# A change to a kernel

A Trainium2 kernel in Tile. Each change is traced through the code before it is run; then its result is given, and at the end why.

## The inputs

From the reference program:

~~~python
D_MODEL = 1024
BATCH = 1
SEQ = 512
DEPTH = 2
N_EVEN = (DEPTH + 1) // 2
N_ODD = DEPTH // 2
HEAD_DIM = 64
ATT_HEADS = D_MODEL // (2 * HEAD_DIM)
ATT_WIDTH = ATT_HEADS * HEAD_DIM
ROPE_DIM = HEAD_DIM // 4
ROPE_THETA = 500000.0
DILATED_BRANCHES = ((128, 1), (512, 4), (2048, 16))
ATT_BLOCK = 128
NEG_INF = -1e30
SSM_WIDTH = D_MODEL - ATT_WIDTH
SSM_GROUP = 16
SSM_GROUPS = SSM_WIDTH // SSM_GROUP
SSM_STATE = 64
EVEN_IN = 3 * ATT_WIDTH + SSM_WIDTH
LRU_WIDTH = D_MODEL
LRU_BLOCKS = 4
LRU_BLOCK_DIM = LRU_WIDTH // LRU_BLOCKS
CONV_WIDTH = 4
RG_C = 8.0
FFN_HIDDEN = -(-8 * D_MODEL // (3 * 256)) * 256
NORM_EPS = 1e-6
kernel_name = 'hybrid_dilated_attn_s5_rglru_block'
~~~

The reference program's inputs, by name, type and shape:

~~~text
x: float32 [1, 512, 1024]
positions: int32 [1, 512]
norm_mix_pre: float32 [2, 1024]
norm_mix_post: float32 [2, 1024]
norm_ffn_pre: float32 [2, 1024]
norm_ffn_post: float32 [2, 1024]
ev_w_in: float32 [1, 1024, 2048]
ev_w_out: float32 [1, 1024, 1024]
s5_a_re: float32 [1, 32, 64]
s5_a_im: float32 [1, 32, 64]
s5_log_dt: float32 [1, 32]
s5_b_re: float32 [1, 32, 64, 16]
s5_b_im: float32 [1, 32, 64, 16]
s5_c_re: float32 [1, 32, 16, 64]
s5_c_im: float32 [1, 32, 16, 64]
s5_d: float32 [1, 32, 16]
s5_w_glu: float32 [1, 512, 512]
od_w_in: float32 [1, 1024, 2048]
od_w_out: float32 [1, 1024, 1024]
rg_conv_w: float32 [1, 4, 1024]
rg_conv_b: float32 [1, 1024]
rg_w_r: float32 [1, 4, 256, 256]
rg_b_r: float32 [1, 1024]
rg_w_i: float32 [1, 4, 256, 256]
rg_b_i: float32 [1, 1024]
rg_lam: float32 [1, 1024]
ffn_w_gate: float32 [2, 1024, 2816]
ffn_w_up: float32 [2, 1024, 2816]
ffn_w_down: float32 [2, 2816, 1024]
~~~

## The kernel

This version passes the check below. Parts that the changes do not touch are left out, as marked.

~~~python
import heapq
import math
from contextlib import ExitStack
import numpy as np
import concourse.bass as bass
import concourse.tile as tile
from concourse import mybir
from concourse._compat import with_exitstack
F32 = mybir.dt.float32
F32R = mybir.dt.float32r
I32 = mybir.dt.int32
AF = mybir.ActivationFunctionType
ALU = mybir.AluOpType
PSUM = bass.MemoryType.PSUM
DRAM = bass.MemoryType.DRAM
P = 128
S = 512
D = 1024
NF = D // P
NT = S // P
HID = 2816
NH = HID // P
HEADS = 8
HD = 64
RH = 8
EPS = 1e-6
SG = 32
SP = 64
CH = 16
TC = 8
NK = S // TC
MAGIC = 12582912.0
S5_FIRST = 8000.0
S5_STEP = 9000.0
EV_TAIL = 4
EXTRA = 10
NORM_CS = (1400.0, 3000.0)
NORM_BC = (1500.0, 3000.0)
NORM_F = 1000.0
NDVE = 1
AT_D = 2
GLU_G = 11
GLU_P = 15
TURN = (12000.0, 12000.0)
# ... lines 45 to 48 left out
XSQ = 0
LOAD_B = 0.0
GELU_A = 0.7978845608028654
GELU_B = 0.044715
def _split_const(v, bits):
    m, e = math.frexp(v)
    return math.ldexp(math.floor(math.ldexp(m, bits)), e - bits)
TWO_PI = 2.0 * math.pi
# ... lines 57 to 59 left out
PI_F = float(np.nextafter(np.float32(math.pi), np.float32(0)))
C_ID = 0
C_BIAS = C_ID + P
C_JR = C_BIAS + 512
C_FREQ = C_JR + 9
C_EYE16 = C_FREQ + RH
C_N = C_EYE16 + CH
# ... lines 67 to 89 left out
):
    nc = tc.nc
    dve, act, pool = nc.vector, nc.scalar, nc.gpsimd
    sb = ctx.enter_context(tc.tile_pool(name="sb", bufs=1))
    psum = ctx.enter_context(tc.tile_pool(name="psum", bufs=1, space=PSUM))
    dr = ctx.enter_context(tc.tile_pool(name="dr", bufs=1, space=DRAM))
    def dump(name, ap):
        if dbg is not None and name in dbg:
            nc.sync.dma_start(dbg[name], ap)
    sets = {}
    def share(**kw):
        for k, v in kw.items():
            sets[k] = list(v)
    def bank(name, use="main"):
        q = sets[use]
        q.append(q.pop(0))
        return psum.tile([P, 512], F32, tag=f"bank{q[-1]}", name=name)
    def side(name):
        return bank(name, "side")
# ... lines 109 to 112 left out
    def start(gen, delay=0.0):
        heapq.heappush(steps, (clock[0] + delay, seq[0], gen))
        seq[0] += 1
    def step_one():
        due, _, gen = heapq.heappop(steps)
        clock[0] = max(clock[0], due)
        try:
            start(gen, next(gen))
        except StopIteration:
            pass
    def tick():
        while steps and steps[0][0] <= clock[0]:
            step_one()
    def drain():
        while steps:
            step_one()
    in_order = [False]
    pe_order = [False]
    ready = set()
    def seq_of(ins):
        if in_order[0]:
            tc.keep_in_program_order(ins)
    class Products:
        def matmul(self, o, lhsT, rhs, start, stop, **kw):
            self.pin(nc.tensor.matmul(o, lhsT=lhsT, rhs=rhs, start=start, stop=stop, **kw))
            n = 1
            for s in rhs.shape[1:]:
                n *= s
            clock[0] += max(n, 128) * 4 / 2.4 if rhs.dtype == F32 else n / 2.4
        def pin(self, ins):
            if in_order[0] or pe_order[0]:
                tc.keep_in_program_order(ins)
        def transpose(self, o, i, ident):
            self.pin(nc.tensor.transpose(o, i, ident))
            clock[0] += P * 2 / 2.4
    pe = Products()
    HT = S // 2
    HS = [slice(0, HT), slice(HT, S)]
    places = [(sb, f"w{i}") for i in range(22)]
    retired = set()
    def place(nm, dtype, base=None):
        p = next(p for p in places if base is None or p[0] is base)
        places.remove(p)
        return p[0].tile([P, S], dtype, tag=p[1], name=nm), p
    def give(ps):
        places.extend(p for p in ps if p not in retired)
    def shaped(t, n):
        return t.rearrange("p (k n) -> p k n", n=n)
    class Raw:
        def __init__(self, nk, n, nm, src=None, base=None):
            self.n, self.step = n, S // n
            self.parts, self.places = [], []
            for i in range(0, nk, self.step):
                t, p = place(f"wraw_{nm}_{i}", F32, base)
                self.parts.append(shaped(t, n))
                self.places.append(p)
                if src is not None:
                    nc.sync.dma_start(self.parts[-1], src[:, i:i + self.step])
        def free(self):
            give(self.places)
    class Chunk:
        def __init__(self, raw, nm, alloc=None, view=None, base=None, eng=None):
            n, self.step = raw.n, raw.step
            eng = eng or dve
            self.places, self.parts = [], []
            for i, src in enumerate(raw.parts):
                pair = []
                for q in ("hi", "lo"):
                    if alloc is not None:
                        t = alloc(f"w{q}_{nm}_{i}")
                    else:
                        t, p = place(f"w{q}_{nm}_{i}", F32R, base)
                        self.places.append(p)
# ... lines 186 to 188 left out
                if view is None:
                    act.activation(hi, src, AF.Copy)
                    eng.tensor_tensor(lo, src, hi.bitcast(F32), op=ALU.subtract)
                else:
                    for j in range(self.step):
                        r = src[:, j].rearrange("p (q g c) -> p q g c", g=8, c=CH)
# ... lines 195 to 197 left out
        def __call__(self, k):
            hi, lo = self.parts[k // self.step]
            return hi[:, k % self.step], lo[:, k % self.step]
        def free(self):
            give(self.places)
    def wchunk(src, nk, n, nm, **kw):
        return Chunk(Raw(nk, n, nm, src), nm, **kw)
    def wcols(w, c0, nk, nm, **kw):
        return wchunk(w[:, c0:c0 + P].rearrange("(k p) n -> p k n", p=P), nk, P, nm, **kw)
    def wrows(w, k0, nk, c0, nm, **kw):
        return wchunk(w[k0 * P:(k0 + nk) * P, c0:c0 + 512].rearrange("(k p) n -> p k n", p=P), nk, 512, nm, **kw)
    def wrows_cg(w, k0, nk, c0, nm, **kw):
        raw = Raw(nk, 512, nm)
        for k in range(nk):
            nc.sync.dma_start(raw.parts[k][:, 0], w[(k0 + k) * P:(k0 + k + 1) * P, c0:c0 + 512].rearrange(
                "(g c) n -> c g n", c=CH))
        return Chunk(raw, nm, **kw)
    def mm3(o, a, bhi, blo, first, last, **kw):
        ahi, alo = a
        pe.matmul(o, lhsT=ahi, rhs=bhi, start=first, stop=False, **kw)
        pe.matmul(o, lhsT=ahi, rhs=blo, start=False, stop=False, **kw)
        pe.matmul(o, lhsT=alo, rhs=bhi, start=False, stop=last, **kw)
        tick()
    cst = sb.tile([P, C_N], F32, name="cst")
    nc.sync.dma_start(cst[:, 0:P], consts[:, 0:P])
    tab_cm = tc.tile_pool(name="s5tab", bufs=1)
    tabp = tab_cm.__enter__()
    first_cm = tc.tile_pool(name="first", bufs=1)
    fp = first_cm.__enter__()
    xtok = [fp.tile([P, D], F32, name=f"xtok{t}") for t in range(NT)]
    vecs = [fp.tile([SP, P], F32, name=f"vec{i}") for i in range(2)]
    def load_x(t, h):
        s = slice(h * 512, h * 512 + 512)
        nc.sync.dma_start(xtok[t][:, s], x[0, t * P:(t + 1) * P, s])
    vcol = {}
    def load_vecs(i, lst):
        row = 0
        for nm, ap in lst:
            f = ap.flatten_outer_dims() if len(ap.shape) > 2 else ap
            n = int(np.prod(ap.shape)) // P
            pool.dma_start(vecs[i][row:row + n, :], f.rearrange("a (b c) -> (a b) c", c=P))
            vcol[nm] = i * SP + row
            row += n
        assert row == SP
    def s5_first():
        rows = fp.tile([SG, 4, SP], F32, name="s5rows")
        dt = fp.tile([P, SG], F32, name="s5dt0")
        nc.scalar.dma_start(dt, s5_log_dt.partition_broadcast(P))
        for i in range(2):
            nc.scalar.dma_start(rows[:, i, :], s5_a_re[0])
            nc.scalar.dma_start(rows[:, 2 + i, :], s5_a_im[0])
        nc.scalar.dma_start(cst[:, C_JR:], consts[:, C_JR:])
        s5_raw.update(rows=rows, dt=dt)
    def s5_loads():
        drow = fp.tile([SG, CH], F32, name="s5drow")
        nc.sync.dma_start(drow, s5_d[0])
        cc = [fp.tile([P, 4, 2, SP], F32, name=f"s5cc{i}") for i in range(2)]
        for i, src in enumerate((s5_c_re, s5_c_im)):
            for h in range(2):
                nc.sync.dma_start(cc[i][:, :, h, :], src[0].rearrange("(t g) c p -> (g c) t p", t=4))
        s5_raw.update(drow=drow, cc=cc)
# ... lines 259 to 272 left out
    posi = sb.tile([NT, P], I32, name="posi")
    nc.sync.dma_start(posi, positions.rearrange("o (t p) -> (o t) p", p=P))
    ident = cst[:, C_ID:C_ID + P]
    ones = sb.tile([P, P], F32, name="ones")
    dve.memset(ones, 1.0)
    neghalf = sb.tile([P, NT], F32, name="neghalf")
    dve.memset(neghalf, -0.5)
    halfpi = sb.tile([P, 1], F32, name="halfpi")
    dve.memset(halfpi, math.pi / 2)
    magic = sb.tile([P, 2], F32, name="magic")
    dve.memset(magic[:, 0:1], MAGIC)
    dve.memset(magic[:, 1:2], -MAGIC)
    sgn = sb.tile([P, 1], F32, name="sgn")
    dve.memset(sgn[0:SP], 1.0)
    dve.memset(sgn[SP:P], -1.0)
    cols = sb.tile([P, P], F32, name="cols")
    def turn_vecs(i, a=0, n=SP):
        b = bank(f"vps{i}{a}", "turned")
        pe.transpose(b[:, 0:n], vecs[i][0:n], ident[0:n, 0:n])
        dve.tensor_copy(cols[:, i * SP + a:i * SP + n], b[:, a:n])
    def col(nm, i):
        r = vcol[nm] + i
        return cols[:, r:r + 1]
    turn_vecs(0, 0, NF)
    def rstd_of(ssum, n, nm, mark=lambda ins: None, eps=None, keep=None):
        t = sb.tile([P, n], F32, tag="rs_t", bufs=2, name=f"rst_{nm}")
        y = sb.tile([P, n], F32, tag="rs_y", bufs=2, name=f"rsy_{nm}")
        if eps is None:
            mark(dve.tensor_scalar(t, ssum, 1.0 / D, EPS, op0=ALU.mult, op1=ALU.add))
        else:
            mark(dve.scalar_tensor_tensor(t, ssum, 1.0 / D, eps, op0=ALU.mult, op1=ALU.add))
        mark(pool.tensor_tensor(y, t, neghalf[:, 0:n], op=ALU.pow))
        if keep is not None:
            dve.tensor_scalar(keep, t, EPS, None, op0=ALU.mult)
        return y
    def col_sums(srcs, t0, n, nm, use="side"):
        b = bank(f"cs_{nm}", use)
        for t in range(n):
            ss = srcs(t0 + t)
            for i, s in enumerate(ss):
                pe.matmul(b[:, t:t + 1], lhsT=s, rhs=ones[:, 0:1], start=(i == 0), stop=(i == len(ss) - 1))
        return b[:, 0:n]
    def bcast_row(r, n, nm, use="side"):
        b = bank(f"bc_{nm}", use)
        for t in range(n):
            pe.matmul(b[:, t * P:(t + 1) * P], lhsT=r[:, t:t + 1].to_broadcast([P, P]), rhs=ident, start=True, stop=True)
        return b[:, 0:n * P]
    def bcast_sb(r, nm, use="side"):
        b = bcast_row(r, NT, nm, use)
        o = sb.tile([P, S], F32, tag="bcast", bufs=1, name=f"bcs_{nm}")
        act.activation(o, b, AF.Copy)
        return o
    xT = [sb.tile([P, S], F32, tag="xT", bufs=NF, name=f"xT_{f}") for f in range(NF)]
    def xg_tiles(nm):
        return ([sb.tile([P, S], F32R, tag="xh", bufs=NF, name=f"xh_{nm}{f}") for f in range(NF)],
                [sb.tile([P, S], F32R, tag="xl", bufs=NF, name=f"xl_{nm}{f}") for f in range(NF)])
    def out_proj(wget, ks, yh, yl, pname, layer, nm, otile, gname, glayer, ntail, tail_alloc, early, eng0=None,
# ... lines 330 to 332 left out
        acc = sb.tile([P, S], F32, tag="sqacc", bufs=2, name=f"oacc_{nm}")
# ... lines 334 to 342 left out
        for i in range(4):
            t = otile(i, f"o_{nm}{i}")
            dve.tensor_copy(t, banks[i])
            if i == 0:
                act.activation(acc, banks[i], AF.Square)
            else:
                q = sb.tile([P, S], F32, tag="sq", bufs=2, name=f"osq_{nm}{i}")
                act.activation(q, banks[i], AF.Square)
                dve.tensor_tensor(acc, acc, q, op=ALU.add)
            o.append(t)
# ... lines 353 to 371 left out
        share(next=(nb,))
        nsum = bank(f"ns_{nm}", "next")
        def next_sums(h, fs, q):
            for i, f in enumerate(fs):
                for t in range(2):
                    c = 2 * h + t
                    pe.pin(nc.tensor.matmul(nsum[:, c:c + 1], lhsT=q[:, i * HT + t * P:i * HT + (t + 1) * P],
                                            rhs=ones[:, 0:1], start=(c == 0 and f == 0), stop=(f == NF - 1),
                                            skip_group_check=True))
        def norm_half(h):
            def srcs(t):
                return [acc[:, t * P:(t + 1) * P], acc2[h][:, t % 2 * P:(t % 2 + 1) * P]]
            yield NORM_CS[h]
            cs = col_sums(srcs, 2 * h, 2, f"{nm}{h}")
            r = rstd_of(cs, 2, f"{nm}{h}", seq_of, None if eps is None else eps[:, 2 * h:2 * h + 2])
            yield NORM_BC[h]
            row = bcast_row(r, 2, f"{nm}{h}")
            late = []
            def split_lo():
                f = late.pop(0)
                seq_of(dve.scalar_tensor_tensor(xl[f][:, HS[h]], xT[f][:, HS[h]], col(gname, glayer * NF + f),
                                                xh[f][:, HS[h]].bitcast(F32), op0=ALU.mult, op1=ALU.subtract))
            for f in range(NF):
                oh, xf = o[f][:, HS[h]], xT[f][:, HS[h]]
                seq_of(dve.scalar_tensor_tensor(oh, oh, col(pname, layer * NF + f), row, op0=ALU.mult, op1=ALU.mult))
                if late and late[0] < max(NDVE, f - 1):
                    split_lo()
                if f < NDVE:
                    seq_of(dve.tensor_tensor(xf, xf, oh, op=ALU.add))
                else:
                    pool.tensor_tensor(xf, xf, oh, op=ALU.add)
                seq_of(act.activation(xh[f][:, HS[h]], xf, AF.Copy, scale=col(gname, glayer * NF + f)))
                if f % 2 == 0:
                    q = sb.tile([P, S], F32, tag="sqacc" if h else "sq", bufs=2, name=f"nsq_{nm}{h}{f}")
                seq_of(act.activation(q[:, HS[f % 2]], xf, AF.Square))
                late.append(f)
                if f % 2 and f > 1:
                    next_sums(h, (f - 3, f - 2), qlast)
                if f % 2:
                    qlast = q
                ready.update((h, q) for q in range(late[0]))
                yield NORM_F
            next_sums(h, (NF - 2, NF - 1), qlast)
            while late:
                split_lo()
            ready.update((h, q) for q in range(NF))
        in_order[0] = True
        for h in range(2):
            for i in range(4):
                b = bank(f"op_{nm}2{h}{i}")[:, 0:HT]
                for j in range(ntail):
                    k = ks[n - ntail + j]
# ... lines 424 to 426 left out
                q = sb.tile([P, HT], F32, tag="sqh", bufs=2, name=f"oqs_{nm}{h}{i}")
                seq_of(dve.tensor_tensor(oh, oh, b, op=ALU.add))
                seq_of(act.activation(q, oh, AF.Square))
                if i < 3:
                    seq_of(dve.tensor_tensor(acc[:, HS[h]], acc[:, HS[h]], q, op=ALU.add))
            acc2[h] = q
            start(norm_half(h))
# ... lines 434 to 438 left out
        sets["main"].insert(0, nb)
        return xh, xl, (first, bs), nsum
    def rows_of(w):
        return lambda k, c0, nm, **kw: wrows(w, k, 2, c0, nm, **kw)
    def x_split(src, h, l, g):
        act.activation(h, src, AF.Copy, scale=g)
        return dve.scalar_tensor_tensor(l, src, g, h.bitcast(F32), op0=ALU.mult, op1=ALU.subtract)
    NFIRST = 4
    def first_cols(lst, nm, eng=None):
        return [wcols(w, c0, NF, f"{nm}{i}", base=sb, eng=eng) for i, (w, c0) in enumerate(lst[:NFIRST])]
    def half_cols(h, ws, xh, xl, bs, nm):
        if bs is None:
            bs = [bank(f"{nm}b{i}") for i in range(NFIRST)]
        for k in range(NF):
            while (h, k) not in ready:
                step_one()
            for i in range(NFIRST):
                for j, w in enumerate(ws[i](k)):
                    pe.matmul(bs[i][:, HS[h]], lhsT=w, rhs=xh[k][:, HS[h]], start=(k + j == 0), stop=False)
                tick()
# ... lines 459 to 477 left out
    def run(gen, mid):
        next(gen)
        mid()
        for _ in gen:
            pass
    def ffn_cols(layer):
        return [(w[layer], n * P) for n in range(NH) for w in (ffn_w_gate, ffn_w_up)]
    def ffn_up(layer, xh, xl, first, nsum, nm, hp):
# ... lines 486 to 488 left out
        HK = NF // 2
        eps = sb.tile([P, NT], F32, tag="eps", bufs=1, name=f"eps_{nm}")
        def mid():
            env["rb"] = bcast_sb(rstd_of(nsum[:, 0:NT], NT, nm, keep=eps), nm, "mid")
        def gated(gt, ut, n):
            act.activation(gt, gt, AF.Silu)
            h = hp.tile([P, S], F32, tag=f"hh{n}", name=f"hh_{nm}{n}")
            dve.tensor_tensor(h, ut, gt, op=ALU.mult)
            hidden.append(h)
        def out_tiles(n):
            return (sb.tile([P, S], F32, tag="gt", bufs=2, name=f"gt_{nm}{n}"),
                    sb.tile([P, S], F32, tag="ut", bufs=2, name=f"ut_{nm}{n}"))
        def evac(i, b):
            n = i // 2
            if i % 2 == 0:
                env[n] = out_tiles(n)
                dve.tensor_tensor(env[n][0], b, env["rb"], op=ALU.mult)
            else:
                act.activation(env[n][1], b, AF.Copy)
                gated(*env[n], n)
# ... lines 509 to 511 left out
        def pair_weights(n, alloc=None, base=None):
            r0, r1 = [Raw(NF, P, f"{nm}{n}{i}", cols2[2 * n + i][0][:, n * P:(n + 1) * P].rearrange(
                "(k p) n -> p k n", p=P), base=base) for i in range(2)]
            (a11, a12), (a21, a22) = r0.parts, r1.parts
            rs = Raw(NF, P, f"s_{nm}{n}", base=base)
            rt = Raw(HK, P, f"t_{nm}{n}")
            (s1, s4), (s2,) = rs.parts, rt.parts
            dve.tensor_tensor(s1, a21, a22, op=ALU.add)
            dve.tensor_tensor(s2, s1, a11, op=ALU.subtract)
            dve.tensor_tensor(a21, a11, a21, op=ALU.subtract)
            dve.tensor_tensor(s4, a12, s2, op=ALU.subtract)
            return [Chunk(t, f"{nm}{n}{q}", alloc=alloc) for t, q in ((r0, "a"), (rs, "c"), (r1, "d"), (rt, "b"))]
# ... lines 524 to 526 left out
        wa, wc, wd, wb = pair_weights(
            NFIRST // 2, lambda name: hp.tile([P, S], F32R, tag=f"hh{next(own)}", name=name), sb)
        t1 = [(xh[k][:, HS[1]], xl[k][:, HS[1]]) for k in range(HK)]
        th, tl = [], []
        for k in range(HK):
            a = hp.tile([P, S], F32, tag=f"hh{7 + k % 2}", name=f"xa_{nm}{k}")
            b = hp.tile([P, S], F32, tag=f"hh{9 + k % 2}", name=f"xb_{nm}{k}")
            act.activation(a, xT[k], AF.Copy, scale=col("g1", layer * NF + k))
            act.activation(b, xT[k + HK], AF.Copy, scale=col("g1", layer * NF + k + HK))
            raw = Raw(4, HT, f"tr_{nm}{k}")
            (t2, t3), (t4, t0) = [(t[:, 0], t[:, 1]) for t in raw.parts]
            dve.tensor_tensor(t0, a[:, HS[1]], a[:, HS[0]], op=ALU.subtract)
# ... lines 539 to 541 left out
            h = hp.tile([P, 3, HT], F32R, tag="tq", bufs=8, name=f"th_{nm}{k}")
            l = hp.tile([P, 3, HT], F32R, tag="tq", bufs=8, name=f"tl_{nm}{k}")
# ... lines 544 to 552 left out
        X = {
# ... lines 554 to 557 left out
        }
        for i, q in enumerate(("t2", "t3", "t4")):
            X[q] = [(th[k][:, i], tl[k][:, i]) for k in range(HK)]
        def product(o, w2, k0, x, onto=False):
            for k in range(HK):
                mm3(o[:, HS[0]], w2(k0 + k), x[k][0], x[k][1], k == 0 and not onto, k == HK - 1, skip_group_check=onto)
        for n in range(NFIRST // 2, NH):
            if n > NFIRST // 2:
# ... lines 566 to 571 left out
            e = sb.tile([P, S], F32, tag="sq", bufs=2, name=f"pu_{nm}{n}")
            p5 = sb.tile([P, HT], F32, tag="sqh", bufs=2, name=f"pv_{nm}{n}")
# ... lines 574 to 579 left out
            act.activation(p5, b2[:, HS[0]], AF.Copy)
            product(b0, wa, HK, X["21"], onto=True)
            product(b1, wd, 0, X["t3"], onto=True)
            product(b2, wc, HK, X["22"], onto=True)
            product(b3, wd, HK, X["t4"])
            for w2 in (wa, wc, wd, wb):
# ... lines 586 to 597 left out
        for n in range(NH):
            if n < 4:
                h, _ = place(f"hi_{nm}{n}", F32R, hp)
            elif n < 16:
                h = sb.tile([P, S], F32R, tag="xh" if n < 12 else "xl", bufs=NF, name=f"hi_{nm}{n}")
            else:
                h = hp.tile([P, 3, HT], F32R, tag="tq", bufs=8, name=f"hi_{nm}{n}")
# ... lines 605 to 608 left out
            else:
                l = hp.tile([P, S], F32R, tag=f"hh{n - 1}", name=f"lo_{nm}{n}")
# ... lines 611 to 614 left out
    def spare(i, name):
        return sb.tile([P, S], F32, tag="gt" if i < 2 else "ut", bufs=2, name=name)
    def ffn(layer, xh, xl, first, nsum):
        with tc.tile_pool(name=f"hid{layer}", bufs=1) as hp:
            places[:0] = [(hp, f"w{i}") for i in range(EXTRA)]
            share(side=(6, 7))
            hh, hl, eps = ffn_up(layer, xh, xl, first, nsum, f"f{layer}", hp)
            def otile(i, name):
                if i < 4:
                    return spare(i, name)
                return hp.tile([P, S], F32, tag=f"hh{i - 1}", name=name)
            free = iter([21, 0, 1, 2, *range(7, 15)])
            def alloc(name):
                return hp.tile([P, S], F32R, tag=f"hh{next(free)}", name=name)
# ... lines 629 to 632 left out
    def ffn_last(xh, xl, first, nsum):
        hp = ctx.enter_context(tc.tile_pool(name="hid1", bufs=1))
        places[:0] = [(hp, f"w{i}") for i in range(EXTRA)]
        share(side=(6, 7))
        hh, hl, eps = ffn_up(1, xh, xl, first, nsum, "f1", hp)
        xk = [None] * (2 * NT)
        for h in range(2):
# ... lines 640 to 647 left out
        for h in range(2):
            nc.sync.dma_start(grow[h], norm_ffn_post[1:2, h * 512:(h + 1) * 512].partition_broadcast(P))
        banks = [[bank(f"fo{t}{h}") if 2 * t + h < 6 else side(f"fo{t}{h}") for h in range(2)] for t in range(NT)]
        def mm(t, h, k, w2):
            hi, lo = w2(h)
            tt = slice(t * P, t * P + P)
            o = banks[t][h]
            pe.matmul(o, lhsT=hh[k][:, tt], rhs=hi, start=(k == 0), stop=False)
            pe.matmul(o, lhsT=hh[k][:, tt], rhs=lo, start=False, stop=False)
            pe.matmul(o, lhsT=hl[k][:, tt], rhs=hi, start=False, stop=(k == NH - 1))
        def wdown(k):
            return wchunk(ffn_w_down[1][k * P:(k + 1) * P, :].rearrange("p (h n) -> p h n", n=S), 2, S, f"fo{k}")
# ... lines 660 to 667 left out
        for t in range(NT):
            ss = sb.tile([P, 2], F32, tag="ss", bufs=2, name=f"ss{t}")
            s0 = sb.tile([P, 1], F32, tag="s0", bufs=2, name=f"s0{t}")
            r = sb.tile([P, 1], F32, tag="rs_y", bufs=2, name=f"rsy_fin{t}")
            ys = []
            for h in range(2):
                for j in range(ntail):
                    mm(t, h, NH - ntail + j, tw[j])
                q = sb.tile([P, S], F32, tag="sq", bufs=2, name=f"fsq{t}{h}")
                act.activation(q, banks[t][h], AF.Square, accum_out=ss[:, h:h + 1])
                if h == 0:
                    pool.tensor_scalar(s0, ss[:, 0:1], 1.0 / D, eps[:, t:t + 1], op0=ALU.mult, op1=ALU.add)
                else:
                    pool.tensor_scalar(r, ss[:, 1:2], 1.0 / D, None, op0=ALU.mult)
                    pool.tensor_tensor(r, r, s0, op=ALU.add)
                    pool.tensor_tensor(r, r, neghalf[:, 0:1], op=ALU.pow)
                y = sb.tile([P, S], F32, tag="gt" if h else "ut", bufs=2, name=f"yo{t}{h}")
                dve.tensor_tensor(y, banks[t][h], grow[h], op=ALU.mult)
                ys.append(y)
            for h, y in enumerate(ys):
                dve.scalar_tensor_tensor(y, y, r, xk[2 * t + h], op0=ALU.mult, op1=ALU.add)
                nc.sync.dma_start(out[0, t * P:(t + 1) * P, h * 512:(h + 1) * 512], y)
    def wrap(pl, a, n, nm, eng=None):
        eng = eng or dve
        k = pl.tile([P, n], F32, tag=f"wr{n}{'' if eng is dve else 'p'}", bufs=1, name=f"wr_{nm}")
# ... lines 693 to 697 left out
        else:
            t = pl.tile([P, n], F32, tag=f"wt{n}", bufs=1, name=f"wt_{nm}")
# ... lines 700 to 703 left out
    def sincos(pl, a, n, nm, sscale=1.0):
        s = pl.tile([P, n], F32, name=f"sin_{nm}")
        c = pl.tile([P, n], F32, name=f"cos_{nm}")
        act.activation(s, a, AF.Sin, scale=sscale)
        dve.scalar_tensor_tensor(a, a, -1.0, a, op0=ALU.mult, op1=ALU.max)
        act.activation(c, a, AF.Sin, scale=-1.0, bias=halfpi)
        return s, c
    def exp_exact(pl, a, n, nm):
        t = pl.tile([P, n], F32, name=f"ex_t_{nm}")
        k = pl.tile([P, n], F32, name=f"ex_k_{nm}")
        e = pl.tile([P, n], F32, name=f"ex_e_{nm}")
# ... lines 715 to 726 left out
    GP = 4
    def s5_turn_a():
        rows = s5_raw["rows"]
        b = bank("s5pps", "turned")
        pe.transpose(b[:, 0:SG], rows[:, 0:2, :].rearrange("g a p -> g (a p)"), ident[0:SG, 0:SG])
        pe.transpose(b[:, SG:2 * SG], rows[:, 2:4, :].rearrange("g a p -> g (a p)"), ident[0:SG, 0:SG])
        ar = fp.tile([P, SG], F32, name="s5ar")
        dve.tensor_copy(ar, b[:, 0:SG])
        ai = fp.tile([P, SG], F32, name="s5ai")
        dve.tensor_copy(ai, b[:, SG:2 * SG])
        s5_raw.update(ar=ar, ai=ai)
    def s5_turn(lp):
        drow = s5_raw["drow"]
        b = bank("s5dps", "turned")
        d2 = fp.tile([SG, CH, 2], F32, name="s5drow2")
        dve.tensor_copy(d2, drow.unsqueeze(2).to_broadcast([SG, CH, 2]))
        for g in range(GP):
            pe.matmul(b[32 * g:32 * g + 32, 64:72], lhsT=d2.rearrange("g c a -> g (c a)"),
                      rhs=ident[0:SG, g:SG:GP], start=True, stop=True)
        d = lp.tile([P, SG // GP], F32, name="s5d")
        dve.tensor_copy(d, b[:, 64:72])
        T = {"d": d}
        bt = [lp.tile([P, SG, CH], F32, tag=f"s5b{i}", name=f"s5b{i}") for i in range(2)]
        T["b"] = bt
        cT = [lp.tile([P, SG, CH], F32, name=f"s5cT{i}") for i in range(2)]
# ... lines 752 to 758 left out
    def s5_params(lp, T):
        with tc.tile_pool(name="s5t", bufs=1) as tp:
            ar, ai, dt = s5_raw["ar"], s5_raw["ai"], s5_raw["dt"]
            edt, _, _ = exp_exact(tp, dt, SG, "dt")
            lam = tp.tile([P, SG], F32, name="s5lam")
            dve.tensor_tensor(lam, ar, edt, op=ALU.mult)
            th = tp.tile([P, SG], F32, name="s5th")
# ... lines 766 to 768 left out
            def outer(o, c, r, n, eng=None):
                (eng or dve).tensor_tensor(o.rearrange("p (g j) -> p g j", j=n), c.unsqueeze(2).to_broadcast([P, SG, n]),
                                  r.unsqueeze(1).to_broadcast([P, SG, n]), op=ALU.mult)
            la = tp.tile([P, SG * 9], F32, name="s5la")
            outer(la, lam, jr, 9)
            mag, mp, ms = exp_exact(tp, la, SG * 9, "mag")
            ph = tp.tile([P, SG * 9], F32, name="s5ph")
            outer(ph, th, jr, 9)
            wrap(tp, ph, SG * 9, "ph")
            ph8 = tp.tile([P, SG], F32, name="s5ph8")
            dve.tensor_scalar(ph8, th, 8.0, None, op0=ALU.mult)
            wrap(tp, ph8, SG, "ph8")
            for nm, src in (("b", ph8), ("a", None)):
                pk = lp.tile([P, SG * 9], F32, name=f"s5pk{nm}")
# ... lines 783 to 789 left out
            sh = tp.tile([P, SG], F32, name="s5sh")
# ... lines 791 to 793 left out
            r8 = lp.tile([P, SG], F32, name="s5r8")
            dve.tensor_copy(r8, m3[:, :, 8])
            T["r8"] = r8
            em = tp.tile([P, SG], F32, name="s5em")
            s1 = ms.rearrange("p (g j) -> p g j", j=9)[:, :, 1]
            p1 = mp.rearrange("p (g j) -> p g j", j=9)[:, :, 1]
            nr = tp.tile([P, SG], F32, name="s5nr")
# ... lines 801 to 809 left out
            den = tp.tile([P, SG], F32, name="s5den")
            den2 = tp.tile([P, SG], F32, name="s5den2")
# ... lines 812 to 815 left out
            qr = tp.tile([P, SG], F32, name="s5qr")
            qi = tp.tile([P, SG], F32, name="s5qi")
            qt = tp.tile([P, SG], F32, name="s5qt")
# ... lines 819 to 827 left out
            a1 = lp.tile([P, SG, 9], F32, name="s5a1")
            a2 = lp.tile([P, SG, 9], F32, name="s5a2")
# ... lines 830 to 833 left out
            mr = tp.tile([P, SG, TC], F32, name="s5mr")
            mi = tp.tile([P, SG, TC], F32, name="s5mi")
            mt = tp.tile([P, SG, TC], F32, name="s5mt")
# ... lines 837 to 845 left out
            m1 = lp.tile([P, SG, TC], F32, name="s5m1")
            m2 = lp.tile([P, SG, TC], F32, name="s5m2")
# ... lines 848 to 854 left out
    def s5_in_table(lp, T, pc):
        gs = slice(pc * GP, pc * GP + GP)
        em = lp.tile([P, GP, CH, TC], F32, tag="s5em", bufs=3, name=f"s5em{pc}")
        tn = lp.tile([P, GP, CH, TC], F32, tag="s5tn", name=f"s5tn{pc}")
        def bb(i):
            return T["b"][i][:, gs].unsqueeze(3).to_broadcast([P, GP, CH, TC])
        def mb(n):
            return T[n][:, gs].unsqueeze(2).to_broadcast([P, GP, CH, TC])
        dve.tensor_tensor(em, bb(0), mb("m1"), op=ALU.mult)
        dve.tensor_tensor(tn, bb(1), mb("m2"), op=ALU.mult)
        dve.tensor_tensor(em, em, tn, op=ALU.add)
        return em
    def s5_out_table(lp, T, pc):
        gs = slice(pc * GP, pc * GP + GP)
        gm = lp.tile([P, GP, 9, CH], F32, tag="s5gm", bufs=3, name=f"s5gm{pc}")
        tm = lp.tile([P, GP, 9, CH], F32, tag="s5tm", name=f"s5tm{pc}")
        def cb(i):
            return T["c"][i][:, gs].unsqueeze(2).to_broadcast([P, GP, 9, CH])
        def ab(n):
            return T[n][:, gs].unsqueeze(3).to_broadcast([P, GP, 9, CH])
        dve.tensor_tensor(gm, cb(0), ab("a1"), op=ALU.mult)
        dve.tensor_tensor(tm, cb(1), ab("a2"), op=ALU.mult)
        dve.tensor_tensor(gm, gm, tm, op=ALU.add)
        return gm
    def s5_phases(lp, T, pc):
        gs = slice(pc * GP, pc * GP + GP)
        cs = lp.tile([P, W4], F32, tag="s5cs", bufs=2, name=f"s5cs{pc}")
        sn = lp.tile([P, W4], F32, tag="s5sn", bufs=2, name=f"s5sn{pc}")
# ... lines 883 to 892 left out
        rr = sb.tile([P, W4], F32, tag="sqh", bufs=2, name=f"s5rr{pc}")
# ... lines 894 to 897 left out
    def swapped(lp, src, nm):
        o = lp.tile([P, W4], F32, tag="s5sw", bufs=2, name=f"s5x{nm}")
        for h in range(2):
            nc.scalar.dma_start(o[h * SP:(h + 1) * SP], src[(1 - h) * SP:(2 - h) * SP])
        return o
    def s5_piece(lp, T, pc, ud, st):
        q, g0 = pc // 2, pc % 2 * GP
        if g0 == 0:
            u = lp.tile([P, 8, NK], F32, tag="s5u", bufs=3, name=f"s5u{q}")
            nc.sync.dma_start(u, ud.rearrange("(g c) (i k) -> (c i) g k", c=CH, i=TC))
            st["u", q] = u
            st["ys", q] = lp.tile([P, 8, NK], F32, tag="s5ys", bufs=2, name=f"s5ys{q}")
# ... lines 910 to 913 left out
        bw = lp.tile([P, GP, P], F32, tag="s5bw", bufs=1, name=f"s5bw{pc}")
# ... lines 915 to 921 left out
        for g in range(GP):
            pe.matmul(b[:, g * NK:(g + 1) * NK], lhsT=bw[:, g, :], rhs=u[:, g0 + g, :], start=True, stop=True)
        st["w"] += 1
        ws = lp.tile([P, W4], F32, tag="s5x1", bufs=2, name=f"s5ws{pc}")
        act.activation(ws, b[:, 0:W4], AF.Copy)
        wx = swapped(lp, ws, f"w{pc}")
        t = lp.tile([P, W4], F32, tag="s5x2", bufs=2, name=f"s5t{pc}")
# ... lines 929 to 931 left out
        gs = lp.tile([P, W4], F32, tag="s5x1", bufs=2, name=f"s5g{pc}")
        dve.tensor_tensor_scan(gs, rr, t, 0.0, op0=ALU.mult, op1=ALU.add)
        yield S5_Z
        zs = lp.tile([P, 15, CH], F32, tag="s5zs", bufs=2, name=f"s5zs{pc}")
        pool.memset(zs[:, 0:7], 0.0)
        b = bank(f"s5zps{pc}", "s5z")
        for g in range(GP):
            pe.matmul(b[32 * g:32 * g + 32, 0:P], lhsT=em[:, g].rearrange("p c i -> p (c i)")[:, 0:P:4],
                      rhs=gm[:, g, 0:TC, :].rearrange("p j c -> p (j c)"), start=True, stop=True)
        act.activation(zs[:, 7:].rearrange("p j c -> p (j c)"), b[:, 0:P], AF.Copy)
        dve.scalar_tensor_tensor(zs[:, 7], cst[:, C_EYE16:C_EYE16 + CH], T["d"][:, pc:pc + 1], zs[:, 7],
                                 op0=ALU.mult, op1=ALU.add)
        tt = lp.tile([P, GP, P], F32, tag="s5tt", bufs=2, name=f"s5tt{pc}")
        for g in range(GP):
            z1 = zs[32 * g:32 * g + 32:2].rearrange("e l c -> e (l c)")[:, 0:P]
            nc.sync.dma_start(tt[:, g, :], bass.AP(z1.tensor, z1.offset, [list(z1.ap)[0], [CH, TC], [1, P]]))
        gx = swapped(lp, gs, f"g{pc}")
        t = lp.tile([P, W4], F32, tag="s5x2", bufs=2, name=f"s5t2{pc}")
        dve.tensor_tensor(t, sn, gx, op=ALU.mult)
        dve.tensor_tensor(gs, cs, gs, op=ALU.mult)
        xs = lp.tile([P, GP, NK], F32, tag="s5xs", bufs=2, name=f"s5xs{pc}")
# ... lines 953 to 958 left out
        for g in range(GP):
            o = yb[:, g * NK:(g + 1) * NK]
            pe.matmul(o, lhsT=gm[:, g, 1:9, :].rearrange("p j c -> p (j c)"), rhs=xs[:, g, :],
                      start=True, stop=False)
            pe.matmul(o, lhsT=tt[:, g, :], rhs=u[:, g0 + g, :], start=False, stop=True)
        act.activation(ys[:, g0:g0 + GP].rearrange("p g k -> p (g k)"), yb[:, 0:W4], AF.Copy)
        if g0:
            yd = dr.tile([P, S], F32, name=f"yd{q}")
            nc.sync.dma_start(yd, ys.rearrange("p g k -> p (g k)"))
            y = sb.tile([P, S], F32, tag="sq" if q < 2 else "sqacc", bufs=2, name=f"s5yf{q}")
# ... lines 969 to 971 left out
    def even_layer():
# ... lines 973 to 977 left out
        for h in range(2):
            for f0 in range(0, NF, 2):
                b = side(f"xps{h}{f0}")
                for i in range(2):
                    for t in range(2):
                        o = i * HT + t * P
                        pe.transpose(b[:, o:o + P], xtok[2 * h + t][:, (f0 + i) * P:(f0 + i + 1) * P], ident)
                for i in range(2):
                    src = b[:, i * HT:(i + 1) * HT]
                    split = x_split(src, xh[f0 + i][:, HS[h]], xl[f0 + i][:, HS[h]], col("g0", f0 + i))
                    act.activation(xT[f0 + i][:, HS[h]], src, AF.Copy)
# ... lines 989 to 997 left out
            if h == 0:
                T = s5_turn(tabp)
# ... lines 1000 to 1002 left out
        ssum = sb.tile([P, NT], F32, name="ssum0")
        sx = sb.tile([P, NT], F32, name="sx0")
        for t in range(NT):
            for h, s in enumerate((ssum, sx)):
                j = sb.tile([P, S], F32, tag="sq", bufs=2, name=f"xsq{t}{h}")
                with tc.issue_after(x_first[t // 2]):
                    act.activation(j, xtok[t][:, h * 512:(h + 1) * 512], AF.Square, accum_out=s[:, t:t + 1])
        dve.tensor_tensor(ssum, ssum, sx, op=ALU.add)
        r1 = rstd_of(ssum, NT, "m0")
        rq = sb.tile([P, NT], F32, name="rq")
        dve.tensor_scalar(rq, r1, -0.125, None, op0=ALU.mult)
        r = sb.tile([P, NT], F32, name="r0")
# ... lines 1015 to 1017 left out
        for q in range(4):
            up = sb.tile([P, TC, NK], F32, tag="gt" if q < 2 else "ut", bufs=2, name=f"up{q}")
            dve.tensor_tensor(up.rearrange("p i k -> p k i")[:, :, ::-1], ub[q].rearrange("p (k i) -> p k i", i=TC),
                              rb.rearrange("p (k i) -> p k i", i=TC), op=ALU.mult)
            ud = dr.tile([P, S], F32, name=f"ud{q}")
# ... lines 1023 to 1026 left out
        with tc.tile_pool(name="even", bufs=1) as lp:
# ... lines 1028 to 1030 left out
    def even_body(w, xh, xl, r, rq, uds, T, lp):
        share(qkv=(4, 0, 1, 2, 3), s5z=(5,), s5w=(6,), s5y=(7,), turn=(2,))
        posf = sb.tile([P, HT], F32, tag="sqh", bufs=2, name="posf")[0:NT, 0:P]
# ... lines 1034 to 1036 left out
        posc = lp.tile([P, NT], F32, name="posc")
        dve.tensor_copy(posc, b[:, 0:NT])
        ang = lp.tile([P, NT * RH], F32, name="ang")
# ... lines 1040 to 1043 left out
        rsn = lp.tile([P, NT, 2, RH], F32, name="rsn")
# ... lines 1045 to 1047 left out
        def load_b():
            for i, src in enumerate((s5_b_re, s5_b_im)):
                for h in range(2):
                    nc.sync.dma_start(T["b"][i][h * SP:(h + 1) * SP], src[0].rearrange("g p c -> p g c"))
            yield 0
# ... lines 1053 to 1056 left out
        def qkv_gemm(s, at_k=lambda k: None):
# ... lines 1058 to 1072 left out
            for t in range(NT):
                of = lp.tile([P, S], F32, tag="av", bufs=4, name=f"v{t}") if s == 2 else spare(t, f"qk{s}{t}")
# ... lines 1075 to 1077 left out
                if s < 2:
# ... lines 1079 to 1081 left out
                    tm = lp.tile([P, HEADS, 2, RH], F32, tag="rp0", bufs=2, name=f"rp{s}{t}")
# ... lines 1083 to 1086 left out
        def turned(ts, s, out):
            yield TURN[s]
            for hp in range(4):
                b = bank(f"tr{s}{hp}", "turn")
                for t in range(NT):
                    pe.transpose(b[:, t * P:(t + 1) * P],
                                 ts[t][:, 2 * hp:2 * hp + 2, :].rearrange("p h d -> p (h d)"), ident)
                o = lp.tile([P, S], F32, tag="qkT", bufs=8, name=f"qkT{s}{hp}")
                act.activation(o, b, AF.Copy)
                out.append(o)
                yield 700.0
        yh, yl = [], []
        late = {}
        def attention(qb, hp, ls, obs):
            nk = (qb + 1) * P
            svs = []
            for e in range(2):
# ... lines 1104 to 1107 left out
                sv = sb.tile([P, S], F32, tag="xh", bufs=NF, name=f"asv{qb}{hp}{e}")
                mn = lp.tile([P, 1], F32, tag="amn", bufs=4, name=f"amn{qb}{hp}{e}")
# ... lines 1110 to 1116 left out
            for e in range(2):
# ... lines 1118 to 1120 left out
                pt = sb.tile([P, S], F32, tag="xl", bufs=NF, name=f"apT{qb}{hp}{e}")
# ... lines 1122 to 1134 left out
            rl = lp.tile([P, HEADS], F32, tag="arl", bufs=2, name=f"arl{qb}")
# ... lines 1136 to 1141 left out
            rs = sb.tile([P, S], F32, tag="xh", bufs=NF, name=f"ars{qb}")
            act.activation(rs, rb, AF.Copy)
            of = sb.tile([P, S], F32, tag="xh", bufs=NF, name=f"aot{qb}")
# ... lines 1145 to 1159 left out
        live, lss, obs = {}, {}, {}
        def scores(i):
            qb, hp = units[i]
            if qb not in lss:
                lss[qb] = lp.tile([P, HEADS], F32, tag="als", bufs=2, name=f"als{qb}")
            live[i] = attention(qb, hp, lss[qb], obs)
            next(live[i])
        def at_k(k):
            if k >= NF - AT_D:
                if k == NF - AT_D:
                    while len(kT) < 4 or st["w"] < 8:
                        step_one()
                    share(score=(1, 6))
                scores(k - NF + AT_D)
        vt = qkv_gemm(2, at_k)
        share(turn=(0, 4), att=(2,), glu=(3, 5, 7, 0))
        for f in range(4):
            yh.append(sb.tile([P, S], F32R, tag="xl", bufs=NF, name=f"yh{f}"))
            yl.append(sb.tile([P, S], F32R, tag="gt" if f < 2 else "ut", bufs=2, name=f"yl{f}"))
        gb, yf = [], []
        def glu():
# ... lines 1181 to 1183 left out
            for q in range(4):
                y = st["yf", q]
                t = lp.tile([P, S], F32, tag="s5tt", bufs=2, name=f"gel{q}")
# ... lines 1187 to 1233 left out
        for i in range(4):
            sg = lp.tile([P, S], F32, tag="s5tt", bufs=2, name=f"glsg{i}")
            with tc.issue_after(late["exp"]):
                act.activation(sg, gb[i], AF.Sigmoid)
            yo = lp.tile([P, S], F32, tag="s5em", bufs=3, name=f"glyo{i}")
            dve.scalar_tensor_tensor(yo.rearrange("p (k i) -> p i k", i=TC), yf[i].rearrange("p (i k) -> p i k", i=TC), 0.5,
                                     sg.rearrange("p (i k) -> p i k", i=TC), op0=ALU.mult, op1=ALU.mult)
            h = lp.tile([P, S], F32R, tag="qkT", bufs=8, name=f"yh{4 + i}")
            l = lp.tile([P, S], F32R, tag="qkT", bufs=8, name=f"yl{4 + i}")
# ... lines 1243 to 1246 left out
        def otile(i, name):
            if i < 4:
                return lp.tile([P, S], F32, tag="s5gm" if i < 3 else "s5bw", bufs=3 if i < 3 else 1, name=name)
            return lp.tile([P, S], F32, tag="av", bufs=4, name=name)
        def wget(k, c0, nm, **kw):
            return (wrows if k < 4 else wrows_cg)(ev_w_out[0], k, 2, c0, nm, **kw)
        dead = iter([(lp, t, b) for t, b in (("s5u", 3), ("s5u", 3), ("s5ys", 2), ("s5ys", 2))] + [(lp, t, 1) for t in ("s5tm", "s5tn")]
                    + [(tabp, t, 1) for t in ("s5b0", "s5b1")])
        def alloc(name):
            pl, tag, bufs = next(dead)
            return pl.tile([P, S], F32R, tag=tag, bufs=bufs, name=name)
        return out_proj(wget, list(range(NF)), yh, yl, "p0", 0, "mo0", otile, "g1", 0, EV_TAIL,
                        alloc, lambda: first_cols(ffn_cols(0), "f0"))
    def odd_cols():
        return [(od_w_in[0], f * P) for f in range(NF)]
    def odd_layer(xh, xl, first, nsum):
        with tc.tile_pool(name="odd", bufs=1) as lp:
            return odd_body(xh, xl, first, nsum, lp)
    def odd_body(xh, xl, first, nsum, lp):
        w = od_w_in[0]
        lam = cols[:, vcol["lam"]:vcol["lam"] + NF]
        la = lp.tile([P, NF], F32, name="la")
        dve.scalar_tensor_tensor(la, lam, -1.0, lam, op0=ALU.mult, op1=ALU.min)
        le, _, _ = exp_exact(lp, la, NF, "lam")
        l2 = lp.tile([P, NF], F32, name="l2")
# ... lines 1272 to 1275 left out
        lt = lp.tile([P, NF], F32, name="lt")
# ... lines 1277 to 1280 left out
        sp8 = lp.tile([P, NF], F32, name="sp8")
        nsp8 = lp.tile([P, NF], F32, name="nsp8")
# ... lines 1283 to 1288 left out
        def mid():
            env["rb"] = bcast_sb(rstd_of(nsum[:, 0:NT], NT, "m1"), "m1", "mid")
        def conv(f, b):
            xp = lp.tile([P, S + 3], F32, tag="xp", bufs=2, name=f"xp{f}")
            dve.memset(xp[:, 0:3], 0.0)
            dve.tensor_tensor(xp[:, 3:], b, env["rb"], op=ALU.mult)
            c = lp.tile([P, S], F32, tag="xc", bufs=NF, name=f"xc{f}")
# ... lines 1296 to 1298 left out
            h = lp.tile([P, S], F32R, tag="ch", bufs=NF, name=f"ch{f}")
            l = lp.tile([P, S], F32R, tag="cl", bufs=NF, name=f"cl{f}")
# ... lines 1301 to 1310 left out
        def gates(blk, after=None):
# ... lines 1312 to 1315 left out
            for n in range(2):
                f = blk * 2 + n
                for i, bn in enumerate(("br", "bi")):
# ... lines 1319 to 1322 left out
                    if i == 0:
                        t = lp.tile([P, S], F32, tag="gr", bufs=NF, name=f"gr{f}")
                        gr.append(t)
                    else:
                        t = lp.tile([P, S + 3], F32, tag="xp", bufs=2, name=f"gi{f}")[:, 0:S]
# ... lines 1328 to 1333 left out
        def recurrence(fs):
            with tc.issue_after(last["sig"]):
                for f in fs:
                    a = lp.tile([P, S], F32, tag="ga", bufs=NF, name=f"ga{f}")
                    act.activation(a, gr[f], AF.Exp, scale=nsp8[:, f:f + 1])
                    last["exp"] = act.activation(gr[f], gr[f], AF.Tanh, scale=sp8[:, f:f + 1]).ins
                    m = sb.tile([P, S], F32, tag="sq", bufs=2, name=f"lm{f}")
# ... lines 1341 to 1349 left out
        def gate_product(f):
            w2 = wcols(w, D + f * P, NF, f"gg{f}")
            b = bank(f"gg{f}")
            for k in range(NF):
                mm3(b, w2(k), xh[k], xl[k], k == 0, k == NF - 1)
            w2.free()
            g = sb.tile([P, S], F32, tag="gt" if f % 4 < 2 else "ut", bufs=2, name=f"gg{f}")
            dve.tensor_tensor(g, b, env["rb"], op=ALU.mult)
            return g
        def gated(f, g):
            with tc.issue_after(last["sqrt"]):
                act.activation(g, g, AF.Gelu_apprx_tanh)
            dve.tensor_tensor(g, g, xc[f], op=ALU.mult)
            h = lp.tile([P, S], F32R, tag="ch", bufs=NF, name=f"y1h{f}")
            l = lp.tile([P, S], F32R, tag="cl", bufs=NF, name=f"y1l{f}")
            act.activation(h, g, AF.Copy)
            dve.tensor_tensor(l, g, h.bitcast(F32), op=ALU.subtract)
            yh.append(h)
            yl.append(l)
# ... lines 1369 to 1381 left out
        def otile(i, name):
            if i < 4:
                return spare(i, name)
            return lp.tile([P, S], F32, tag="gr", bufs=NF, name=name)
        free = iter(["ga"] * 8 + ["xc"] * 4)
        def alloc(name):
            return lp.tile([P, S], F32R, tag=next(free), bufs=NF, name=name)
        return out_proj(rows_of(od_w_out[0]), list(range(NF)), yh, yl, "p0", 1, "mo1", otile, "g1", 1, 6,
                        alloc, lambda: first_cols(ffn_cols(1), "f1"))
    xh, xl, first, nsum = even_layer()
    for f in range(NF):
        dump(f"x1_{f}", xT[f])
    xh, xl, first, nsum = ffn(0, xh, xl, first, nsum)
# ... lines 1395 to 1398 left out
    xh, xl, first, nsum = odd_layer(xh, xl, first, nsum)
# ... lines 1400 to 1402 left out
_INS = ['x', 'positions', 'norm_mix_pre', 'norm_mix_post', 'norm_ffn_pre', 'norm_ffn_post',
# ... lines 1404 to 1406 left out
_OUTS = [((1, 512, 1024), 'float32')]
def kernel(**inputs):
# ... lines 1409 to 1415 left out
    for name, a in [(n, inputs[n]) for n in _INS] + [("consts", _constants())]:
        a = _np.ascontiguousarray(a)
        arrays[f"in_{name}_dram"] = a
        args.append(nc.dram_tensor(f"in_{name}_dram", a.shape, _mybir.dt.from_np(a.dtype), kind="ExternalInput").ap())
    for i, (shape, dtype) in enumerate(_OUTS):
        dt = _mybir.dt.from_np(_np.dtype(dtype))
        args.append(nc.dram_tensor(f"out_{i}_dram", shape, dt, kind="ExternalOutput").ap())
# ... lines 1423 to 1428 left out
~~~

## The check

Each version is built for the chip and then run in the instruction-level simulator with its race detector on. The run must end, and the outputs must be finite and agree with the reference within bounds. A version can fail by a data race, a semaphore race, a deadlock, NaN or inf, wrong values, a read of memory that it has not written, or a refusal by the build. The simulator fills memory that was never written with NaN and refuses most reads of bytes that still belong to an earlier tile. Tile gives a tile its slot at its first write; tiles of one tag take their slots in the order in which the code first writes them, while other ready work may be reordered; a deadlock over slots is found when the kernel is built.

## Change 1, to the kernel above

~~~diff
--- before.py
+++ after.py
@@ -371,13 +371,6 @@
         nb = sets["main"].pop(0)
         share(next=(nb,))
         nsum = bank(f"ns_{nm}", "next")
-        def next_sums(h, fs, q):
-            for i, f in enumerate(fs):
-                for t in range(2):
-                    c = 2 * h + t
-                    pe.pin(nc.tensor.matmul(nsum[:, c:c + 1], lhsT=q[:, i * HT + t * P:i * HT + (t + 1) * P],
-                                            rhs=ones[:, 0:1], start=(c == 0 and f == 0), stop=(f == NF - 1),
-                                            skip_group_check=True))
         def norm_half(h):
             def srcs(t):
                 return [acc[:, t * P:(t + 1) * P], acc2[h][:, t % 2 * P:(t % 2 + 1) * P]]
@@ -387,6 +380,8 @@
             yield NORM_BC[h]
             row = bcast_row(r, 2, f"{nm}{h}")
             late = []
+            sq = [sb.tile([P, S], F32, tag="sqacc" if h else "sq", bufs=2, name=f"nsq_{nm}{h}{i}")[:, HS[j]]
+                  for i in range(2) for j in range(2)]
             def split_lo():
                 f = late.pop(0)
                 seq_of(dve.scalar_tensor_tensor(xl[f][:, HS[h]], xT[f][:, HS[h]], col(gname, glayer * NF + f),
@@ -401,17 +396,17 @@
                 else:
                     pool.tensor_tensor(xf, xf, oh, op=ALU.add)
                 seq_of(act.activation(xh[f][:, HS[h]], xf, AF.Copy, scale=col(gname, glayer * NF + f)))
-                if f % 2 == 0:
-                    q = sb.tile([P, S], F32, tag="sqacc" if h else "sq", bufs=2, name=f"nsq_{nm}{h}{f}")
-                seq_of(act.activation(q[:, HS[f % 2]], xf, AF.Square))
+                seq_of(act.activation(sq[f % 3] if f else sq[3], xf, AF.Square))
+                if f > 1:
+                    seq_of(dve.tensor_tensor(sq[3], sq[3], sq[(f - 1) % 3], op=ALU.add))
                 late.append(f)
-                if f % 2 and f > 1:
-                    next_sums(h, (f - 3, f - 2), qlast)
-                if f % 2:
-                    qlast = q
                 ready.update((h, q) for q in range(late[0]))
                 yield NORM_F
-            next_sums(h, (NF - 2, NF - 1), qlast)
+            seq_of(dve.tensor_tensor(sq[3], sq[3], sq[(NF - 1) % 3], op=ALU.add))
+            for t in range(2):
+                c = 2 * h + t
+                pe.pin(nc.tensor.matmul(nsum[:, c:c + 1], lhsT=sq[3][:, t * P:(t + 1) * P], rhs=ones[:, 0:1],
+                                        start=True, stop=True))
             while late:
                 split_lo()
             ready.update((h, q) for q in range(NF))
~~~

### Trace

1. The diff, hunk by hunk.
- Hunk 1 removes `next_sums`. It accumulated over f into `nsum[:, c:c + 1]` (the bank reserved by `share(next=(nb,))`) with `skip_group_check=True`.
- Hunk 2 adds a list `sq` of four half-width views in `norm_half`, from tag `"sqacc" if h else "sq"`, `bufs=2`, after `row` is made.
- Hunk 3 replaces the per-pair tile `q` and its squares. The Square goes to `sq[f % 3]`, or to `sq[3]` for f = 0. For f > 1 a VectorE add folds `sq[(f - 1) % 3]` into `sq[3]`.
- Hunk 3 also adds one last fold after the loop and two matmuls per half into `nsum` columns 2h and 2h+1, with `start=True, stop=True`.

2. Removed names. `next_sums` and `qlast` were called or read only inside `norm_half` in the printed lines, and every such place is replaced. Parts of out_proj are left out and no guess is made about them. The `q` in `ready.update((h, q) for q in range(late[0]))` is the generator's own variable, so the loss of the local `q` does not reach it.

3. Does the index arithmetic add each f exactly once?
- f=0: write sq[3]. f=1: write sq[1], no add.
- f=2: write sq[2], add sq[1]. f=3: write sq[0], add sq[2].
- f=4: write sq[1], add sq[0] (f=3). f=5: write sq[2], add sq[1] (f=4).
- f=6: write sq[0], add sq[2] (f=5). f=7: write sq[1], add sq[0] (f=6).
- After the loop: add sq[(8-1)%3] = sq[1] (f=7).
All eight squares land once in `sq[3]`. The overwrite of sq[1] at f=4 comes after its read at f=2, an ordinary tracked dependency. The arithmetic is right.

4. Are the new matmuls right in PSUM? Each takes `sq[3][:, t * P:(t + 1) * P]`, t = 0, 1, which are columns 0:128 and 128:256 of a 256-wide view, in bounds. Output is one fp32 column in `nsum`. The start flag clears written bits over the whole 2 KiB bank for the quadrants written, but not data, as the Trainium skill states under PSUM. No later matmul accumulates onto columns 0 to 3, because each is a complete one-matmul group. `bcast_sb`, through `bcast_row`, writes four such groups in one bank and reads them all. This closes.

5. Operand legality. The VectorE add has three fp32 SBUF operands, all starting at partition 0, shape [128, 256]. ScalarE Square writes fp32 SBUF. The TensorE operands are fp32 SBUF with output to PSUM. All legal.

6. How many tiles does the list make? The lines are `sq = [sb.tile([P, S], F32, tag="sqacc" if h else "sq", bufs=2, name=f"nsq_{nm}{h}{i}")[:, HS[j]]` and `for i in range(2) for j in range(2)]`. The element expression, including the `sb.tile(...)` call, is evaluated for every (i, j), not once per i:
- (0,0): tile A, left half, sq[0].
- (0,1): tile B, right half, sq[1].
- (1,0): tile C, left half, sq[2].
- (1,1): tile D, right half, sq[3].
That is four `tile()` calls, so four tiles of [128, 512] of one tag, each using half of its columns. The name carries only i, so A and B share a name, as do C and D. Does an equal name make one tile? Slots are shared by tag, and each call allocates a tile; nothing in the printed code treats the name as a lookup key. `gate_product` uses `f"gg{f}"` both for a bank and for an `sb` tile, so a repeated name across pools is tolerated at least.

7. Do four tiles fit two slots by rotation? For h=0, tag "sq", first writes in code order:
- f=0: `act.activation(sq[3], ...)` first writes D. It takes slot 1 once the older `osq_` tiles are done.
- f=1: Square into sq[1] first writes B. It takes slot 2.
- f=2: Square into sq[2] first writes C. Both slots are held by D and B, so C needs one of them released.
- f=3: Square into sq[0] would first write A.
A release depends on all accessors of a tile. D is accessed by every add, by the final `dve.tensor_tensor(sq[3], sq[3], sq[(NF - 1) % 3], op=ALU.add)` and by the two `nsum` matmuls. B is accessed again at f=4 (write), f=5 (add), f=7 (write) and in the final add.

8. Can either release happen before C is written? D's add at f=3 is `sq[3] += sq[2]`, which reads C, so every later D access, the matmuls included, follows C's write. D cannot be released first. B's final read is in the last add on D, which follows that same f=3 add on D. B's release also requires C written. So C's write waits for a slot, and each slot's release waits for C's write: a cycle.

9. Can reordering break it? Suppose C got a slot before B or D. The first-write order for one tag is code order: D, B, C, A. Even under another order, the running sum D stays live to the end and all of A, B, C are used in turn until f=6 or later, with adds chained through D. Three tiles (D, A, B) have accessors at the end of the chain, while only two slots exist. No order frees a slot early enough.

10. The old code against this: it made one tile at f = 0, 2, 4, 6, each finished by `next_sums` two steps later, so two slots rotated. The new list holds all four alive through the loop. Two tiles with two views each would have fitted two slots; the printed comprehension does not give that.

11. The h=1 half: tag "sqacc", two slots, one first held by `acc`. `acc` is last read by `col_sums` of that half, upstream of `row`, so it can be released. D and B then hold both slots and C meets the same cycle. The failure repeats there, but h=0 of the first `out_proj` meets it already.

12. Weighing. The arithmetic, PSUM flags and operand rules hold. A refusal over the repeated name is possible but rests on unseen builder behaviour. The slot cycle is certain from the printed lines, on every schedule: four mutually live tiles in two slots of tag "sq", found when the kernel is built. The forecast is a deadlock over slots at the Square for f=2 in `norm_half(0)`.

Verdict before the run: it deadlocks (chance of passing: 4 in 100).

### Result

The version deadlocked.

~~~text
DeadlockException: Deadlock detected!
Tile wraw_f030_4_3717 (needed by I-3718, InstDMACopy from kernel.py::170) is waiting for a slot of tag 'w12' of pool 'sb' (bufs=1); all of that tag's slots are held by whi_f00_0_2942.
Tile wraw_f031_0_3719 (needed by I-3720, InstDMACopy from kernel.py::170) is waiting for a slot of tag 'w13' of pool 'sb' (bufs=1); all of that tag's slots are held by wlo_f00_0_2943.
Tile wraw_f031_4_3721 (needed by I-3722, InstDMACopy from kernel.py::170) is waiting for a slot of tag 'w18' of pool 'sb' (bufs=1); all of that tag's slots are held by whi_f00_1_2946.
Tile wraw_f040_0_3863 (needed by I-3864, InstDMACopy from kernel.py::170) is waiting for a slot of tag 'w8' of pool 'sb' (bufs=1); all of that tag's slots are held by wraw_f021_0_3485.
Tile wraw_f040_4_3865 (needed by I-3866, InstDMACopy from kernel.py::170) is waiting for a slot of tag 'w9' of pool 'sb' (bufs=1); all of that tag's slots are held by wraw_f021_4_3487.
Tile nsq_mo001_3128 (needed by I-3177, InstActivation from kernel.py::399) is waiting for a slot of tag 'sq' of pool 'sb' (bufs=2); all of that tag's slots are held by nsq_mo000_3127, nsq_mo001_3129.
If the tiles on a line above must be live at the same time, raise bufs= for their tag or give some of them another tag.
  line 1418, in kernel: with _tile.TileContext(nc, schedule_with_timeline_sim=True) as tc:
~~~

## Trying a fix

Steps 6 to 8 found this fault: the message's `nsq_mo001_3128`, wanted by the activation at kernel.py::399, is the third tile, while `nsq_mo000_3127` and `nsq_mo001_3129` hold tag 'sq'. The repair must supply four views from two `tile()` calls, which serves both halves.

~~~diff
--- before.py
+++ after.py
@@ -381,6 +381,6 @@
             row = bcast_row(r, 2, f"{nm}{h}")
             late = []
-            sq = [sb.tile([P, S], F32, tag="sqacc" if h else "sq", bufs=2, name=f"nsq_{nm}{h}{i}")[:, HS[j]]
-                  for i in range(2) for j in range(2)]
+            sq2 = [sb.tile([P, S], F32, tag="sqacc" if h else "sq", bufs=2, name=f"nsq_{nm}{h}{i}") for i in range(2)]
+            sq = [sq2[i][:, HS[j]] for i in range(2) for j in range(2)]
             def split_lo():
                 f = late.pop(0)
~~~

Two tiles now fill the two slots, and their four disjoint half views serve as the ring of three squares and the running sum. In half 1 the slot of `acc` comes free after `col_sums`, ahead of the first Square. Both tiles now live through the whole loop, so a left-out user of "sq" or "sqacc" between the steps could still block; the printed users come before the loop or after the half is ready. The waits on the weight tags should vanish with the cycle. Chance of passing: 88 in 100.

The patched version passed the check.

The pass confirms that two tiles carry the four views through both halves wherever the build calls `out_proj`; two calls are printed, and the end of `ffn`, which returns the same four values, is left out. The patched version was not run on a chip. The "must" above is too strict: the message also offers a higher `bufs=` or another tag, and two `tile()` calls are the repair that keeps to the two slots. The patch cures the fault: the folds, the removal of `next_sums` and the two `nsum` matmuls per half stay, and no part of the change is given up. The run does not show that half 1 would have blocked alone. The printed lines show no other place to mend.

## Why change 1 failed

The deciding rule is Tile's slot rule, which the message bears out: tiles of one tag that must be live together need as many slots, since a slot comes free only after the last access of its tile.

Before the change the tile made at f = 0 was last read by `next_sums` at f = 3, ahead of the first write of the third tile at f = 4, so two slots could rotate.

On a chip. The build stops while the instructions are being ordered, so no program exists and nothing reaches a chip.

The trace in hindsight. The forecast was right, and by the real cause. Steps 6 to 8 decided it.

Step 10 is false in "each finished by `next_sums` two steps later": the tile made at f = 0 is read by `next_sums` at f = 3, three steps after it was made, and the last one, made at f = 6, after the loop.

The doubt in step 12 over the repeated name is settled as far as the build went: it accepted two `nsq_mo001` tiles with different ids. The deadlock that step 11 expects for h = 1 was never reached; the patched version passes in both halves.

To carry over. When scratch views are built in a loop or a comprehension, count how often `tile()` itself is evaluated, and compare the tiles that stay live together with the `bufs` of their tag.
